# Even column split of the 1056 frames, with the final norm's row groups and their statistics buffer adapted to it

A Trainium2 kernel in raw Bass, reviewed for correctness before it was run.

## The reference

~~~python
import jax, jax.numpy as jnp
from jax import lax
import numpy as np
D_MODEL = 1024
BATCH = 1
SEQ = 1024
DEPTH = 2
DEC_BATCH = 1
DEC_SEQ = 32
PAST_LEN = 256
CHUNK = 64
N_AB_LAYERS = (DEPTH + 1) // 2
N_C_LAYERS = DEPTH // 2
A_WIDTH = D_MODEL // 2
B_WIDTH = D_MODEL // 2
B_GROUPS = 8
B_HEAD_DIM = B_WIDTH // B_GROUPS
GMLP_CHUNK = 128
CONV_A_WIDTH = 31
C_WIDTH = D_MODEL
CONV_C_WIDTH = 3
D_FF = 2816
CONV_F_WIDTH = 3
EPS = 1e-6
kernel_name = "hybrid_streaming_conv_gmlp_encoder_step"
def rmsnorm(x, g):
    xf = x.astype(jnp.float32)
    y = xf * lax.rsqrt(jnp.mean(xf * xf, axis=-1, keepdims=True) + EPS)
    return (y * g.astype(jnp.float32)).astype(x.dtype)
def layernorm(x, g, b):
    xf = x.astype(jnp.float32)
    mu = jnp.mean(xf, axis=-1, keepdims=True)
    xc = xf - mu
    y = xc * lax.rsqrt(jnp.mean(xc * xc, axis=-1, keepdims=True) + EPS)
    return (y * g.astype(jnp.float32) + b.astype(jnp.float32)).astype(x.dtype)
def causal_dwconv(x, past, w):
    width = w.shape[0]
    xp = jnp.concatenate([past.astype(x.dtype), x], axis=1)
    y = lax.conv_general_dilated(xp, w[:, None, :].astype(x.dtype), window_strides=(1,), padding="VALID",
                                 dimension_numbers=("NWC", "WIO", "NWC"), feature_group_count=x.shape[-1])
    return y, xp[:, xp.shape[1] - (width - 1):]
def chunk_mask(length):
    i = jnp.arange(length)
    return (i[None, :] // CHUNK) <= (i[:, None] // CHUNK)
def spatial_gating(u, v, ws, bs):
    bsz, t, _ = v.shape
    length = min(t, GMLP_CHUNK)
    n = t // length
    w = jnp.where(chunk_mask(length)[None], ws[:, :length, :length], 0.0)
    vc = v.reshape(bsz, n, length, B_GROUPS, B_HEAD_DIM)
    s = jnp.einsum("gij,bnjgd->bnigd", w, vc) + bs[:, :length].T[None, None, :, :, None]
    return u * s.reshape(bsz, t, B_WIDTH)
def mixer_ab(h, past_a, w_in, conv_w, conv_b, lna_g, lna_b, lnv_g, lnv_b, ws, bs, w_out):
    z = h @ w_in
    a_val, a_gate, u, v = jnp.split(z, [A_WIDTH, 2 * A_WIDTH, 2 * A_WIDTH + B_WIDTH], axis=-1)
    a = a_val * jax.nn.sigmoid(a_gate)
    a_conv, new_past_a = causal_dwconv(a, past_a, conv_w)
    a_out = jax.nn.silu(layernorm(a_conv + conv_b, lna_g, lna_b))
    v = layernorm(v, lnv_g, lnv_b)
    b_out = spatial_gating(u, v, ws, bs)
    y = jnp.concatenate([a_out, b_out], axis=-1) @ w_out
    return y, new_past_a, v
def mixer_c(h, past_c, w_in, conv_w, w_out):
    z = h @ w_in
    bg, cg, hx = jnp.split(z, 3, axis=-1)
    hc, new_past_c = causal_dwconv(cg * hx, past_c, conv_w)
    return (bg * hc) @ w_out, new_past_c
def conv_ffn(h, past_f, w_up, conv_w, w_down):
    z = h @ w_up
    g, up = jnp.split(z, 2, axis=-1)
    gc, new_past_f = causal_dwconv(g, past_f, conv_w)
    return (jax.nn.silu(gc) * up) @ w_down, new_past_f
def trunk(x, past_a, past_c, past_f, norm_mix, norm_ffn, norm_final, w_in_ab, conv_a_w, conv_a_b, ln_a_g, ln_a_b,
          ln_v_g, ln_v_b, ws_b, bs_b, w_out_ab, w_in_c, conv_c_w, w_out_c, w_up, conv_f_w, w_down):
    new_a, new_c, new_f, v_rows = [], [], [], []
    for l in range(DEPTH):
        h = rmsnorm(x, norm_mix[l])
        i = l // 2
        if l % 2 == 0:
            y, pa, v = mixer_ab(h, past_a[i], w_in_ab[i], conv_a_w[i], conv_a_b[i], ln_a_g[i], ln_a_b[i],
                                ln_v_g[i], ln_v_b[i], ws_b[i], bs_b[i], w_out_ab[i])
            new_a.append(pa)
            v_rows.append(v)
        else:
            y, pc = mixer_c(h, past_c[i], w_in_c[i], conv_c_w[i], w_out_c[i])
            new_c.append(pc)
        x = x + y
        h = rmsnorm(x, norm_ffn[l])
        y, pf = conv_ffn(h, past_f[l], w_up[l], conv_f_w[l], w_down[l])
        new_f.append(pf)
        x = x + y
    return rmsnorm(x, norm_final), jnp.stack(new_a), jnp.stack(new_c), jnp.stack(new_f), jnp.stack(v_rows)
def setup_inputs(seed: int = 0) -> dict:
    key = jax.random.key(seed)
    ks = jax.random.split(key, 24)
    nrm = jax.random.normal
    f32 = jnp.float32
    d = D_MODEL
    return {
        "x_prompt": nrm(ks[0], (BATCH, SEQ, d), f32),
        "x_sample": nrm(ks[1], (DEC_BATCH, DEC_SEQ, d), f32),
        "state_conv_a": 0.5 * nrm(ks[2], (N_AB_LAYERS, DEC_BATCH, CONV_A_WIDTH - 1, A_WIDTH), f32),
        "state_conv_c": nrm(ks[3], (N_C_LAYERS, DEC_BATCH, CONV_C_WIDTH - 1, C_WIDTH), f32),
        "state_ffn": nrm(ks[4], (DEPTH, DEC_BATCH, CONV_F_WIDTH - 1, D_FF), f32),
        "norm_mix": 1.0 + 0.05 * nrm(ks[5], (DEPTH, d), f32),
        "norm_ffn": 1.0 + 0.05 * nrm(ks[6], (DEPTH, d), f32),
        "norm_final": 1.0 + 0.05 * nrm(ks[7], (d,), f32),
        "w_in_ab": nrm(ks[8], (N_AB_LAYERS, d, 2 * A_WIDTH + 2 * B_WIDTH), f32) * d ** -0.5,
        "conv_a_w": nrm(ks[9], (N_AB_LAYERS, CONV_A_WIDTH, A_WIDTH), f32) * CONV_A_WIDTH ** -0.5,
        "conv_a_b": 0.02 * nrm(ks[10], (N_AB_LAYERS, A_WIDTH), f32),
        "ln_a_g": 1.0 + 0.05 * nrm(ks[11], (N_AB_LAYERS, A_WIDTH), f32),
        "ln_a_b": 0.02 * nrm(ks[12], (N_AB_LAYERS, A_WIDTH), f32),
        "ln_v_g": 1.0 + 0.05 * nrm(ks[13], (N_AB_LAYERS, B_WIDTH), f32),
        "ln_v_b": 0.02 * nrm(ks[14], (N_AB_LAYERS, B_WIDTH), f32),
        "ws_b": nrm(ks[15], (N_AB_LAYERS, B_GROUPS, GMLP_CHUNK, GMLP_CHUNK), f32) * GMLP_CHUNK ** -0.5,
        "bs_b": 1.0 + 0.05 * nrm(ks[16], (N_AB_LAYERS, B_GROUPS, GMLP_CHUNK), f32),
        "w_out_ab": nrm(ks[17], (N_AB_LAYERS, A_WIDTH + B_WIDTH, d), f32) * (A_WIDTH + B_WIDTH) ** -0.5,
        "w_in_c": nrm(ks[18], (N_C_LAYERS, d, 3 * C_WIDTH), f32) * d ** -0.5,
        "conv_c_w": nrm(ks[19], (N_C_LAYERS, CONV_C_WIDTH, C_WIDTH), f32) * CONV_C_WIDTH ** -0.5,
        "w_out_c": nrm(ks[20], (N_C_LAYERS, C_WIDTH, d), f32) * C_WIDTH ** -0.5,
        "w_up": nrm(ks[21], (DEPTH, d, 2 * D_FF), f32) * d ** -0.5,
        "conv_f_w": nrm(ks[22], (DEPTH, CONV_F_WIDTH, D_FF), f32) * CONV_F_WIDTH ** -0.5,
        "w_down": nrm(ks[23], (DEPTH, D_FF, d), f32) * D_FF ** -0.5,
    }
def reference(x_prompt, x_sample, state_conv_a, state_conv_c, state_ffn, norm_mix, norm_ffn, norm_final,
              w_in_ab, conv_a_w, conv_a_b, ln_a_g, ln_a_b, ln_v_g, ln_v_b, ws_b, bs_b, w_out_ab,
              w_in_c, conv_c_w, w_out_c, w_up, conv_f_w, w_down):
    bp = x_prompt.shape[0]
    dt = x_prompt.dtype
    past_a_p = [jnp.zeros((bp, CONV_A_WIDTH - 1, A_WIDTH), dt) for _ in range(N_AB_LAYERS)]
    past_c_p = [jnp.zeros((bp, CONV_C_WIDTH - 1, C_WIDTH), dt) for _ in range(N_C_LAYERS)]
    past_f_p = [jnp.zeros((bp, CONV_F_WIDTH - 1, D_FF), dt) for _ in range(DEPTH)]
    y_prompt, new_conv_a_prompt, new_conv_c_prompt, new_ffn_prompt, _ = trunk(
        x_prompt, past_a_p, past_c_p, past_f_p, norm_mix, norm_ffn, norm_final, w_in_ab, conv_a_w, conv_a_b,
        ln_a_g, ln_a_b, ln_v_g, ln_v_b, ws_b, bs_b, w_out_ab, w_in_c, conv_c_w, w_out_c, w_up, conv_f_w, w_down)
    past_a_s = [state_conv_a[i] for i in range(N_AB_LAYERS)]
    past_c_s = [state_conv_c[i] for i in range(N_C_LAYERS)]
    past_f_s = [state_ffn[l] for l in range(DEPTH)]
    y_sample, new_conv_a_sample, new_conv_c_sample, new_ffn_sample, new_gmlp_v_sample = trunk(
        x_sample, past_a_s, past_c_s, past_f_s, norm_mix, norm_ffn, norm_final, w_in_ab, conv_a_w, conv_a_b,
        ln_a_g, ln_a_b, ln_v_g, ln_v_b, ws_b, bs_b, w_out_ab, w_in_c, conv_c_w, w_out_c, w_up, conv_f_w, w_down)
    return (y_prompt, y_sample, new_conv_a_prompt, new_conv_a_sample, new_conv_c_prompt, new_conv_c_sample,
            new_ffn_prompt, new_ffn_sample, new_gmlp_v_sample)
_drawn_inputs = setup_inputs
def setup_inputs(seed=0):
    import zlib
    import numpy as np
    out = dict(_drawn_inputs(seed))
    spreads = {}
    factors = {'conv_a_b': 2.819, 'ln_a_b': 5.895, 'ln_v_b': 3.01}
    for name, (base, spread) in spreads.items():
        noise = np.random.default_rng([zlib.crc32(name.encode()), seed]).standard_normal(out[name].shape)
        drawn = base * np.exp(spread * noise) if base else spread * noise
        out[name] = __import__('jax').numpy.asarray(drawn.astype(out[name].dtype))
    for name, factor in factors.items():
        out[name] = (out[name] * factor).astype(out[name].dtype)
    return out
~~~

## The kernel before

This version passed the check below.

Parts that the change does not touch are left out, as marked.

~~~python
import numpy as np
import concourse.bass as bass
from concourse import mybir
from contextlib import ExitStack
F32 = mybir.dt.float32
F32R = mybir.dt.float32r
ALU = mybir.AluOpType
ACT = mybir.ActivationFunctionType
P = 128
D = 1024
SEQ = 1024
DEC = 32
DFF = 2816
AW = 512
TAPS_A = 31
EPS = 1e-6
KD = D // P
SAMPLE = SEQ
COLS = SEQ + DEC
CUTS = (0, 400, 800, COLS)
CH = CUTS[1]
REST = COLS - CUTS[2]
GAP = 2
GAP_COLS = COLS + GAP
ROW_TILES = 9
FF_TILES = DFF // P
FF_BLOCKS = FF_TILES // 2
SLAB = 8 * P
HA = TAPS_A - 1
A_COLS = HA + SEQ + HA + DEC
AO_COLS = A_COLS - HA
AO_SAMPLE = SEQ + HA
POOL_TAPS = 10
DVE_TAPS = TAPS_A - POOL_TAPS
_SIZES = [("gain", 5 * KD), ("conv_a_w", 4 * TAPS_A), ("conv_a_b", 4), ("ln_a_g", 4), ("ln_a_b", 4),
          ("ln_v_g", 4), ("ln_v_b", 4), ("state_a", 4 * HA), ("conv_c_w", KD * 3), ("state_c", KD * 2),
          ("conv_f_w", 2 * FF_TILES * 3), ("state_f", 2 * FF_TILES * 2)]
OFF = {}
_at = 0
for _name, _size in _SIZES:
    OFF[_name] = _at
    _at += _size
N_CONST = _at
AB_SLABS = 24
JOB_A = [0, 2, 4, 14]
JOB_V = [6, 7, 9, 11]
JOB_VT = [8, 10, 12, 13]
JOB_S = [16, 18, 20, 22]
JOB_DOWN_B = 24
JOB_DOWN_A = 32
AB_JOBS = 40
ROWS_STEP = 9
SPREAD_STEP = 21
FINAL_ROWS = [[(0, 100), (100, 100), (200, 100), (300, 100)], [(400, 100), (500, 100), (600, 100), (700, 100)],
              [(800, P), (928, P)]]
FINAL_STATS = sum(len(rows) for rows in FINAL_ROWS)
DVE_Y = 5
FF_SLABS = 6 * FF_BLOCKS
FF_JOBS = 12 * FF_BLOCKS
C_SLABS = 32
C_JOBS = 56
JOB0 = [0, AB_JOBS, AB_JOBS + FF_JOBS, AB_JOBS + FF_JOBS + C_JOBS]
SLAB0 = [0, AB_SLABS, AB_SLABS + FF_SLABS, AB_SLABS + FF_SLABS + C_SLABS]
N_SLABS = AB_SLABS + 2 * FF_SLABS + C_SLABS
N_JOBS = JOB0[3] + FF_JOBS
FINAL_JOB = N_JOBS - KD
assert FINAL_JOB % 2 == 0
def _jobs_after_slab():
    after = []
    for c in (0, 1, 2):
        after += [JOB_A[c] + 1, JOB_A[c] + 2]
    after += [j + 1 for j in JOB_V]
    after += [JOB_A[3] + 1, JOB_A[3] + 2]
    after += [j + 2 for j in JOB_S]
    after += [JOB_DOWN_B + 2 * (s + 1) for s in range(4)]
    after += [JOB_DOWN_A + 2 * (s + 1) for s in range(4)]
    for phase in (1, 2, 3):
        at = JOB0[phase]
        if phase == 2:
            steps = ([1] * 12 + [4] * 4) * 2
        else:
            steps = [1] * 4 + ([1] * 4 + [4, 4]) * (FF_BLOCKS - 1) + [4, 4]
        for s in steps:
            at += s
            after.append(at)
    return after
AFTER = _jobs_after_slab()
def evacuated(job):
    return job + 1 if isinstance(job, int) and job < JOB_V[0] else job - 7
POOL_SUMS = 3
DVE_SUMS = KD - POOL_SUMS - 1
ACT0 = [0, 8, 8 + FF_TILES, 8 + FF_TILES + KD]
CONV0 = [None, 0, FF_TILES, FF_TILES + KD]
def build(nc, x_in, slabs, consts_in, mix_in, bs_in, lnv_in, y_out, a_state, c_state, f_state, v_out):
    with ExitStack() as ctx:
        def sb(name, cols, dt=F32):
            return ctx.enter_context(nc.sbuf_tensor(name, [P, cols], dt))
        def sem(name):
            return ctx.enter_context(nc.semaphore(name))
        x = sb("x", KD * COLS)
        xg_hi = sb("xg_hi", KD * COLS, F32R)
        xg_lo = sb("xg_lo", KD * COLS, F32R)
        act_hi = sb("act_hi", 4 * COLS, F32R)
        act_lo = sb("act_lo", 4 * COLS, F32R)
        raw = sb("raw", 2 * SLAB)
        w_hi = sb("w_hi", 2 * SLAB, F32R)
        w_lo = sb("w_lo", 2 * SLAB, F32R)
        r_rows = sb("r_rows", COLS)
        sumsq = sb("sumsq", ROW_TILES * P)
        work = sb("work", 4 * A_COLS + 2 * COLS + 2 * AO_COLS)
        const = sb("const", N_CONST)
        ident = sb("ident", P)
        ones = sb("ones", 64)
        minus_half = sb("minus_half", FINAL_STATS)
        mean_sq = sb("mean_sq", FINAL_STATS)
        mean_sq_s = sb("mean_sq_s", 1)
        r_col = sb("r_col", FINAL_STATS)
        bn = sb("bn", ROW_TILES * 6)
        mv = sb("mv", ROW_TILES * 2)
        var_eps = sb("var_eps", ROW_TILES)
        rstd = sb("rstd", ROW_TILES)
        neg_mean = sb("neg_mean", ROW_TILES)
        conv_s = sb("conv_s", 4 * DEC)
        mix_bias = sb("mix_bias", P + DEC)
        new_a = sb("new_a", 4 * 2 * HA)
        new_c = sb("new_c", KD * 4)
        new_f = sb("new_f", 2 * FF_TILES * 4)
        psum = ctx.enter_context(nc.psum_tensor("psum", [P, 8, 512], F32))
        def cst(name, at, n=1):
            return const[:, bass.ds(OFF[name] + at, n)]
        x_t = x[:].rearrange("p (m n) -> p m n", m=KD)
        hi_t = xg_hi[:].rearrange("p (m n) -> p m n", m=KD)
        lo_t = xg_lo[:].rearrange("p (m n) -> p m n", m=KD)
        ah_t = act_hi[:].rearrange("p (m n) -> p m n", m=4)
        al_t = act_lo[:].rearrange("p (m n) -> p m n", m=4)
        def chunk(c):
            return slice(CUTS[c], CUTS[c + 1])
        GW = GAP_COLS + 2
        conv_in = [work[:, i * GW:(i + 1) * GW] for i in range(2)]
        conv_out = [work[:, (2 + i) * GW:(2 + i) * GW + GAP_COLS] for i in range(2)]
        factor = [work[:, (4 + i) * GW:(4 + i) * GW + COLS] for i in range(2)]
        prod = [work[:, (6 + i) * GW:(6 + i) * GW + COLS] for i in range(2)]
        a_in = [work[:, c * A_COLS:(c + 1) * A_COLS] for c in range(4)]
        a_out = [work[:, c * A_COLS:c * A_COLS + AO_COLS] for c in range(4)]
        tmp = [work[:, 4 * A_COLS + i * COLS:4 * A_COLS + (i + 1) * COLS] for i in range(2)]
        at = 4 * A_COLS + 2 * COLS
        tap_prod = [sumsq[:, 0:AO_COLS], work[:, at:at + AO_COLS]]
        conv_acc = psum[:, 6:8, :].rearrange("p a b -> p (a b)")
        square = [work[:, m * COLS:(m + 1) * COLS] for m in range(KD)]
        v_rows = x[:, 0:ROW_TILES * AW].rearrange("p (t f) -> p t f", t=ROW_TILES)
        at = ROW_TILES * AW
        mix_w = x[:, at:at + 8 * P].rearrange("p (g i) -> p g i", g=8)
        at += 8 * P
        mix_b = x[:, at:at + 4 * P].rearrange("p (c i) -> p c i", c=4)
        at += 4 * P
        lnv_g = x[0:DEC, at:at + AW]
        lnv_b = x[0:DEC, at + AW:at + 2 * AW]
        lnv = x[0:DEC, at:at + 2 * AW]
        assert at + 2 * AW <= KD * COLS - AO_COLS
        pool_sum = [x[:, KD * COLS - AO_COLS:KD * COLS], work[:, 4 * A_COLS + 2 * COLS + AO_COLS:]]
        gains_loaded = sem("gains_loaded")
        const_loaded = sem("const_loaded")
        x_loaded = [sem(f"x_loaded{m}") for m in range(KD)]
        mix_loaded = sem("mix_loaded")
        raw_loaded = [sem(f"raw_loaded{i}") for i in range(2)]
        weights_hi = sem("weights_hi")
        weights_ready = sem("weights_ready")
        consts_made = sem("consts_made")
        pad_cleared = sem("pad_cleared")
        tile_done = sem("tile_done")
        tile_evacuated = sem("tile_evacuated")
        xg_hi_ready = sem("xg_hi_ready")
        xg_ready = sem("xg_ready")
        square_ready = sem("square_ready")
        squares_summed = sem("squares_summed")
        stats_ready = sem("stats_ready")
        mean_sq_ready = sem("mean_sq_ready")
        r_col_ready = sem("r_col_ready")
        r_spread = sem("r_spread")
        r_ready = sem("r_ready")
        state_saved = sem("state_saved")
        history_set = sem("history_set")
        conv_tap = sem("conv_tap")
        factor_ready = sem("factor_ready")
        product_done = sem("product_done")
        act_hi_ready = sem("act_hi_ready")
        act_ready = sem("act_ready")
        act_free = sem("act_free")
        sigmoid_done = sem("sigmoid_done")
        glu_written = sem("glu_written")
        a_tap = sem("a_tap")
        a_tap_product = sem("a_tap_product")
        a_pool_sum = sem("a_pool_sum")
        a_conv_done = sem("a_conv_done")
        a_acc_s = sem("a_acc_s")
        early_sum = sem("early_sum")
        v_evacuated = sem("v_evacuated")
        mix_bias_ready = sem("mix_bias_ready")
        mix_times_r = sem("mix_times_r")
        ln_spread = sem("ln_spread")
        ln_copied = sem("ln_copied")
        x_scaled = sem("x_scaled")
        y_ready_pool = sem("y_ready_pool")
        a_rows_ready = sem("a_rows_ready")
        row_stats = sem("row_stats")
        row_moments = sem("row_moments")
        var_eps_set = sem("var_eps_set")
        var_ready = sem("var_ready")
        rstd_ready = sem("rstd_ready")
        neg_mean_ready = sem("neg_mean_ready")
        v_ready = sem("v_ready")
        v_sample_ready = sem("v_sample_ready")
        mask_set = sem("mask_set")
        a_scaled = sem("a_scaled")
        a_scaled_pool = sem("a_scaled_pool")
# ... lines 216 to 288 left out
        def _(pe):
# ... lines 290 to 294 left out
            def bank(pset, c):
                return psum[:, 3 * pset + c, 0:CUTS[c + 1] - CUTS[c]]
            def up_part(pset, slot, ks):
                last = None
# ... lines 299 to 485 left out
            def chunk_stats(c):
                pe.wait_ge(squares_summed, DVE_SUMS * (5 + c))
                for t, (at, rows) in enumerate(FINAL_ROWS[c]):
                    n = 4 * c + t
                    last = nc.tensor.matmul(psum[0:rows, 7, n:n + 1], sumsq[:, at:at + rows],
                                            ones[:, 0:1], start=True, stop=True)
                last.then_inc(stats_ready, 1)
            def chunk_spread(c):
                if c:
                    pe.wait_ge(r_ready, 8 + c)
                pe.wait_ge(r_col_ready, 5 + c)
                for t, (at, rows) in enumerate(FINAL_ROWS[c]):
                    at -= CUTS[c]
                    last = nc.tensor.matmul(psum[:, 6, at:at + rows],
                                            r_col[:, 4 * c + t:4 * c + t + 1].to_broadcast([P, P]),
                                            ident[:, 0:rows], start=True, stop=True)
                last.then_inc(r_spread, 1)
            for c in range(3):
                cols = chunk(c)
                width = CUTS[c + 1] - CUTS[c]
                for m in range(KD):
                    if c and m == 3:
# ... lines 508 to 523 left out
        def _(pool):
# ... lines 525 to 541 left out
            def r_of_frames(p):
                pool.wait_ge(mean_sq_ready, p + 1)
                nc.gpsimd.tensor_tensor(r_col[:, 0:ROW_TILES], mean_sq[:, 0:ROW_TILES], minus_half[:, 0:ROW_TILES],
                                        ALU.pow).then_inc(r_col_ready, 1)
            def pool_taps(c, first, end):
# ... lines 547 to 598 left out
            def chunk_r(c):
                pool.wait_ge(mean_sq_ready, 5 + c)
                n = slice(4 * c, 4 * c + len(FINAL_ROWS[c]))
                nc.gpsimd.tensor_tensor(r_col[:, n], mean_sq[:, n], minus_half[:, n], ALU.pow).then_inc(r_col_ready, 1)
            def chunk_y(c):
                cols = chunk(c)
# ... lines 605 to 623 left out
        def _(act):
# ... lines 625 to 681 left out
            def v_out_of_psum(c):
# ... lines 683 to 688 left out
                b = 3 * (job % 2)
                nc.scalar.activation(tmp[c % 2][:, 0:CUTS[2]].rearrange("p (c n) -> p c n", c=2),
                                     psum[:, b:b + 2, 0:CH], ACT.Copy)
                nc.scalar.activation(tmp[c % 2][:, chunk(2)], psum[:, b + 2, 0:REST],
# ... lines 693 to 739 left out
            ln_out_of_psum(1, 3)
            def a_silu(c):
                act.wait_ge(a_normed, c + 1)
                nc.scalar.activation(a_out[c], a_out[c], ACT.Silu, scale=cst("ln_a_g", c),
                                     bias=cst("ln_a_b", c)).then_inc(a_silu_done, 1)
            a_silu(0)
            a_silu(1)
            for c in range(4):
                if 1 <= c <= 2:
                    a_silu(c + 1)
                act.wait_ge(a_silu_done, c + 1)
                if c < 3:
                    act.wait_ge(act_free, c + 1)
                else:
                    act.wait_ge(tile_done, JOB_DOWN_A)
                nc.scalar.activation(ah_t[:, c, 0:SEQ], a_out[c][:, 0:SEQ], ACT.Copy)
                nc.scalar.activation(ah_t[:, c, SAMPLE:SAMPLE + DEC], a_out[c][:, AO_SAMPLE:AO_SAMPLE + DEC],
                                     ACT.Copy).then_inc(act_hi_ready, 1)
            for s in range(4):
                hi(21 + s)
                for m in (2 * s, 2 * s + 1):
                    make_xg(1, m, JOB_DOWN_A + m)
            def last_down(p, job, slab):
                hi(slab + 1)
                for m in range(4):
                    make_xg(p + 1, m, job + m)
                hi(slab + 2)
                for m in range(4, 8):
                    make_xg(p + 1, m, job + m)
            def ffn(p):
                job, slab, a0, t0 = JOB0[p], SLAB0[p], ACT0[p], CONV0[p]
                for q in range(2):
                    hi(slab + 1 + 2 * q)
                    hi(slab + 2 + 2 * q)
                    silu_gate(t0 + q, q)
                    hidden_hi(a0 + q, q, q)
                for i in range((FF_BLOCKS - 1) // 2):
                    for b in range(2):
                        for step in range(6):
                            n = slab + 5 + 6 * b + step
                            split_hi(i * 12 + n, n % 2, i * 24 + AFTER[n - 2])
                            f = 2 * b + step // 2
                            if step in (1, 3):
                                silu_gate(i * 4 + (t0 + 2 + f), f % 2)
                            if step in (2, 4):
                                f = 2 * b + step // 2 - 1
                                hidden_hi(i * 4 + (a0 + 2 + f), f % 2, (2 + f) % 4)
                if p < 3:
                    last_down(p, job + FF_JOBS - 8, slab + FF_SLABS - 2)
            ffn(1)
            for half in range(2):
                job, slab, a0 = JOB0[2] + 28 * half, SLAB0[2] + 16 * half, ACT0[2] + 4 * half
                for t in range(4):
                    hi(slab + 3 * t + 1)
                    hi(slab + 3 * t + 2)
                    hi(slab + 3 * t + 3)
                    hidden_hi(a0 + t, t % 2, t)
                hi(slab + 13)
                hi(slab + 14)
                if half == 0:
                    hi(slab + 15)
                    hi(slab + 16)
                else:
                    last_down(2, job + 20, slab + 14)
            ffn(3)
            hi(N_SLABS - 1)
            for c in range(3):
                cols = chunk(c)
                for m in range(KD):
                    act.wait_ge(tile_evacuated, evacuated(FINAL_JOB + KD * c + m))
                    nc.scalar.activation(square[m][:, cols], x_t[:, m, cols], ACT.Square).then_inc(square_ready, 1)
                    if m >= DVE_Y:
                        act.wait_ge(square_ready, KD * (4 + c) + m + 1)
                        nc.scalar.activation(x_t[:, m, cols], x_t[:, m, cols], ACT.Identity,
                                             scale=cst("gain", 4 * KD + m)).then_inc(x_scaled, 1)
        @block.vector
        def _(dve):
            def wide_banks(pset):
                return psum[:, 3 * pset:3 * pset + 2, 0:CH]
            def rest_bank(pset, at=0, end=REST):
                return psum[:, 3 * pset + 2, at:end]
            def wide(ap):
                return ap[:, 0:CUTS[2]].rearrange("p (c n) -> p c n", c=2)
            def times_r(job, pset, out):
                dve.wait_ge(tile_done, job + 1)
                dve.tensor_tensor(wide(out), wide_banks(pset), wide(r_rows), ALU.mult)
                dve.tensor_tensor(out[:, chunk(2)], rest_bank(pset), r_rows[:, chunk(2)],
                                  ALU.mult).then_inc(tile_evacuated, 1)
            def times_r_gapped(job, pset, g):
                prompt = SEQ - CUTS[2]
                dve.wait_ge(tile_done, job + 1)
                dve.tensor_tensor(wide(g[:, 2:]), wide_banks(pset), wide(r_rows), ALU.mult)
                dve.tensor_tensor(g[:, 2 + CUTS[2]:2 + SEQ], rest_bank(pset, 0, prompt), r_rows[:, CUTS[2]:SEQ], ALU.mult)
                dve.tensor_tensor(g[:, 2 + SAMPLE + GAP:2 + GAP_COLS], rest_bank(pset, prompt), r_rows[:, SAMPLE:COLS],
                                  ALU.mult).then_inc(tile_evacuated, 1)
            def late_squares(p, m, cols=slice(0, COLS)):
                n = DVE_SUMS * p
                dve.wait_ge(square_ready, KD * p + m + 1)
                if m > 5:
                    dve.wait_ge(squares_summed, n + m - 5)
                part = square[4][:, cols]
                dve.tensor_tensor(part, part, square[m][:, cols], ALU.add).then_inc(squares_summed, 1)
                if m == KD - 1:
                    dve.wait_ge(squares_summed, n + 3)
                    dve.wait_ge(early_sum, POOL_SUMS * (p + 1))
                    dve.tensor_tensor(sumsq[:, cols], sumsq[:, cols], part, ALU.add).then_inc(squares_summed, 1)
            def xg_low(p, m):
                dve.wait_ge(xg_hi_ready, KD * p + m + 1)
                dve.scalar_tensor_tensor(lo_t[:, m, :], x_t[:, m, :], cst("gain", p * KD + m),
                                         hi_t[:, m, :].bitcast(F32), ALU.mult,
                                         ALU.subtract).then_inc(xg_ready, 1)
            def clear_pad():
                dve.memset(sumsq[:, COLS:ROW_TILES * P], 0.0).then_inc(pad_cleared, 1)
            def add_down(job, pset, m, loaded=None):
                if loaded is not None:
                    dve.wait_ge(x_loaded[m], loaded)
                dve.wait_ge(tile_done, job + 1)
                dve.wait_ge(tile_evacuated, evacuated(job - 1))
                dve.tensor_tensor(wide(x_t[:, m, :]), wide_banks(pset), wide(x_t[:, m, :]), ALU.add)
                dve.tensor_tensor(x_t[:, m, chunk(2)], rest_bank(pset), x_t[:, m, chunk(2)],
                                  ALU.add).then_inc(tile_evacuated, 1)
            def last_down(p, job, pset):
                clear_pad()
                for m in range(KD):
                    add_down(job + m, (pset + m) % 2, m)
                    if m >= 1:
                        xg_low(p + 1, m - 1)
                    if m >= 6:
                        late_squares(p + 1, m - 1)
                xg_low(p + 1, KD - 1)
                late_squares(p + 1, KD - 1)
            def rms(p, tail):
                dve.wait_ge(stats_ready, p + 1)
                dve.tensor_scalar(mean_sq[:, 0:ROW_TILES], psum[:, tail, CH + 2:CH + 2 + ROW_TILES], 1.0 / D, EPS, ALU.mult,
                                  ALU.add).then_inc(mean_sq_ready, 1)
                dve.wait_ge(r_spread, p + 1)
                dve.tensor_copy(r_rows[:, 0:1024], psum[:, 6:8, :].rearrange("p a b -> p (a b)")).then_inc(r_ready, 1)
                dve.tensor_copy(r_rows[:, 1024:COLS],
                                psum[:, tail, CH + 30:CH + 30 + COLS - 1024]).then_inc(r_ready, 1)
                dve.wait_ge(r_ready, 2 * (p + 1))
            def conv3(t, par, w_at, w_name, state_at, state_name, new, new_at):
                g = conv_in[par]
                last_frames = g[:, 992:GAP_COLS + 2].rearrange("p (a b) -> p a b", b=34)[:, :, 32:34]
                dve.tensor_scalar(new[:, bass.ds(new_at, 4)].rearrange("p (a b) -> p a b", a=2), last_frames,
                                  1.0, None, ALU.mult).then_inc(state_saved, 1)
                dve.tensor_scalar(g[:, 2 + SEQ:2 + SEQ + GAP], cst(state_name, state_at, 2), 1.0, None,
                                  ALU.mult).then_inc(history_set, 1)
                dve.wait_ge(history_set, t + 1)
                dve.tensor_scalar(conv_out[par], g[:, 0:GAP_COLS], cst(w_name, w_at), None,
                                  ALU.mult).then_inc(conv_tap, 1)
                for k in (1, 2):
                    dve.wait_ge(conv_tap, t * 3 + k)
                    dve.scalar_tensor_tensor(conv_out[par], g[:, k:k + GAP_COLS], cst(w_name, w_at + k), conv_out[par],
                                             ALU.mult, ALU.add).then_inc(conv_tap, 1)
            def hidden_lo(a, par, slot):
                dve.wait_ge(act_hi_ready, a + 1)
                dve.tensor_tensor(al_t[:, slot, :], prod[par], ah_t[:, slot, :].bitcast(F32),
                                  ALU.subtract).then_inc(act_ready, 1)
            dve.wait_ge(gains_loaded, 16)
            clear_pad()
            dve.memset(mv[:], 0.0).then_inc(pad_cleared, 1)
            for m in range(KD):
                xg_low(0, m)
            for m in range(5, KD):
                late_squares(0, m)
            dve.wait_ge(squares_summed, DVE_SUMS)
            for c in range(4):
                dve.memset(a_in[c][:, 0:HA], 0.0).then_inc(glu_written, 1)
            dve.wait_ge(stats_ready, 1)
            dve.tensor_scalar(mean_sq_s[0:DEC, :], psum[0:DEC, 0, CH + 20:CH + 21], 1.0 / D, EPS, ALU.mult, ALU.add)
            rms(0, 0)
            def tap(c, k):
                acc_s = conv_s[:, c * DEC:(c + 1) * DEC]
                if k < DVE_TAPS:
                    w = cst("conv_a_w", c * TAPS_A + k)
                    src, src_s = a_in[c][:, k:k + SEQ], a_in[c][:, AO_SAMPLE + k:AO_SAMPLE + k + DEC]
                if k == 0:
                    dve.wait_ge(glu_written, 4 * (c + 2))
                    if c:
                        dve.wait_ge(a_conv_done, 2 * c)
                    b = cst("conv_a_b", c)
                    dve.tensor_scalar(conv_acc, src, w, b, ALU.mult, ALU.add).then_inc(a_tap, 1)
                    dve.tensor_scalar(acc_s, src_s, w, b, ALU.mult, ALU.add).then_inc(a_acc_s, 1)
                elif k < DVE_TAPS:
                    dve.wait_ge(a_tap, DVE_TAPS * c + k)
                    dve.scalar_tensor_tensor(conv_acc, src, w, conv_acc, ALU.mult, ALU.add).then_inc(a_tap, 1)
                    dve.wait_ge(a_acc_s, DVE_TAPS * c + k)
                    dve.scalar_tensor_tensor(acc_s, src_s, w, acc_s, ALU.mult, ALU.add).then_inc(a_acc_s, 1)
                else:
                    dve.wait_ge(a_tap, DVE_TAPS * (c + 1))
                    dve.wait_ge(a_acc_s, DVE_TAPS * (c + 1))
                    dve.wait_ge(a_pool_sum, (POOL_TAPS - 1) * (c + 1))
                    part = pool_sum[c % 2]
                    dve.tensor_tensor(a_out[c][:, 0:SEQ], conv_acc, part[:, 0:SEQ], ALU.add).then_inc(a_conv_done, 1)
                    dve.tensor_tensor(a_out[c][:, AO_SAMPLE:AO_SAMPLE + DEC], acc_s,
                                      part[:, AO_SAMPLE:AO_SAMPLE + DEC], ALU.add).then_inc(a_conv_done, 1)
            def taps(first, end):
                for step in range(first, end):
                    tap(step // (DVE_TAPS + 1), step % (DVE_TAPS + 1))
            def glu(c):
                a = a_in[c]
                dve.wait_ge(sigmoid_done, c + 1)
                dve.tensor_tensor(a[:, HA:HA + SEQ], tmp[0][:, 0:SEQ], tmp[1][:, 0:SEQ],
                                  ALU.mult).then_inc(glu_written, 1)
                dve.tensor_tensor(a[:, A_COLS - DEC:A_COLS], tmp[0][:, SAMPLE:SAMPLE + DEC],
                                  tmp[1][:, SAMPLE:SAMPLE + DEC], ALU.mult).then_inc(glu_written, 1)
                if c == 0:
                    dve.wait_ge(const_loaded, 16)
                dve.tensor_copy(a[:, HA + SEQ:HA + SEQ + HA], cst("state_a", c * HA, HA)).then_inc(glu_written, 1)
                dve.wait_ge(glu_written, 4 + 4 * c + 3)
                last_frames = a[:, 992:A_COLS].rearrange("p (a b) -> p a b", b=62)[:, :, 32:62]
                dve.tensor_copy(new_a[:, c * 2 * HA:(c + 1) * 2 * HA].rearrange("p (a b) -> p a b", a=2),
                                last_frames).then_inc(glu_written, 1)
            mv_t = mv[:].rearrange("p (t s) -> p t s", s=2)
            def row_moment(seen, t, rows):
                n = P if t < 8 else DEC
                dve.bn_stats(bn[0:n, 6 * t:6 * t + 6], rows).then_inc(row_stats, 1)
                dve.wait_ge(row_stats, seen + 1)
                dve.bn_aggr(mv[0:n, 2 * t:2 * t + 2], bn[0:n, 6 * t:6 * t + 6]).then_inc(row_moments, 1)
            def neg_mean_rstd(n):
                dve.wait_ge(rstd_ready, n)
                dve.scalar_tensor_tensor(neg_mean[:], mv_t[:, :, 0], -1.0, rstd[:], ALU.mult,
                                         ALU.mult).then_inc(neg_mean_ready, 1)
            def v_statistics():
                dve.wait_ge(v_evacuated, 8)
                dve.wait_ge(pad_cleared, 2)
                dve.wait_ge(var_eps_set, 1)
                for t in range(ROW_TILES):
                    row_moment(t, t, v_rows[0:P if t < 8 else DEC, t, :])
                dve.wait_ge(row_moments, ROW_TILES)
                dve.scalar_tensor_tensor(var_eps[:, 0:8], mean_sq[:, 0:8], EPS, mv_t[:, 0:8, 1], ALU.mult, ALU.add)
                dve.scalar_tensor_tensor(var_eps[0:DEC, 8:9], mean_sq_s[0:DEC, :], EPS, mv_t[0:DEC, 8:9, 1],
                                         ALU.mult, ALU.add).then_inc(var_ready, 1)
            def v_sample():
                dve.wait_ge(v_ready, ROW_TILES)
                dve.wait_ge(mix_loaded, 48)
                dve.tensor_tensor(lnv_g, lnv_g, v_rows[0:DEC, 8, :], ALU.mult).then_inc(v_sample_ready, 1)
                dve.wait_ge(v_sample_ready, 1)
                dve.tensor_tensor(lnv_g, lnv_g, lnv_b, ALU.add).then_inc(v_sample_ready, 1)
            def mixed(c):
                s = 3 * (JOB_S[c] % 2)
                g, b = cst("ln_v_g", c), cst("ln_v_b", c)
                dve.wait_ge(tile_done, JOB_S[c] + 1)
                dve.scalar_tensor_tensor(mix_bias[:, 0:P], psum[:, s + 2, DEC:DEC + P], b, mix_b[:, c, :],
                                         ALU.mult, ALU.add).then_inc(mix_bias_ready, 1)
                dve.scalar_tensor_tensor(mix_bias[:, P:P + DEC], psum[:, s + 2, DEC + P:2 * DEC + P], b,
                                         mix_b[:, c, 0:DEC], ALU.mult, ALU.add).then_inc(mix_bias_ready, 1)
                dve.wait_ge(mix_bias_ready, 2 * (c + 1))
                dve.scalar_tensor_tensor(tmp[1][:, 0:SEQ].rearrange("p (n i) -> p n i", i=P),
                                         psum[:, s:s + 2, :].rearrange("p a (b i) -> p (a b) i", i=P), g,
                                         mix_bias[:, 0:P].rearrange("p (a i) -> p a i", a=1).to_broadcast([P, 8, P]),
                                         ALU.mult, ALU.add)
                dve.scalar_tensor_tensor(tmp[1][:, SAMPLE:SAMPLE + DEC], psum[:, s + 2, 0:DEC], g,
                                         mix_bias[:, P:P + DEC], ALU.mult, ALU.add).then_inc(tile_evacuated, 1)
                dve.wait_ge(tile_evacuated, evacuated(JOB_S[c]))
                dve.tensor_tensor(tmp[1], tmp[1], r_rows[:], ALU.mult).then_inc(mix_times_r, 1)
            def gated_b(c):
                job = JOB_S[c] + 1
                dve.wait_ge(tile_done, job + 1)
                dve.wait_ge(mix_times_r, c + 1)
                dve.tensor_tensor(wide(tmp[0]), wide_banks(job % 2), wide(tmp[1]), ALU.mult)
                dve.tensor_tensor(tmp[0][:, chunk(2)], rest_bank(job % 2), tmp[1][:, chunk(2)],
                                  ALU.mult).then_inc(tile_evacuated, 1)
            def b_low(c):
                dve.wait_ge(act_hi_ready, c + 1)
                dve.tensor_tensor(al_t[:, c, :], tmp[0], ah_t[:, c, :].bitcast(F32),
                                  ALU.subtract).then_inc(act_ready, 1)
            times_r(0, 0, tmp[0])
            times_r(1, 1, tmp[1])
            glu(0)
            taps(0, 3)
            times_r(2, 0, tmp[0])
            taps(3, 9)
            times_r(3, 1, tmp[1])
            taps(9, 11)
            glu(1)
            taps(11, 14)
            times_r(4, 0, tmp[0])
            taps(14, 20)
            times_r(5, 1, tmp[1])
            taps(20, 22)
            glu(2)
            dve.wait_ge(mix_loaded, 48)
            dve.memset(mix_w[64:P, :, 0:64], 0.0).then_inc(mask_set, 1)
            taps(22, 51)
            v_statistics()
            taps(51, 53)
            neg_mean_rstd(1)
            times_r(14, 0, tmp[0])
            taps(53, 58)
            v_sample()
            times_r(15, 1, tmp[1])
            taps(58, 60)
            glu(3)
            for c in range(4):
                step = 60 + 6 * c
                mixed(c)
                taps(step, step + 5)
                gated_b(c)
                if c < 3:
                    taps(step + 5, step + 6)
                b_low(c)
            taps(83, 84)
            add_down(JOB_DOWN_B, 0, 0, loaded=32)
            taps(84, 4 * (DVE_TAPS + 1))
            add_down(JOB_DOWN_B + 1, 1, 1, loaded=32)
            for t in range(ROW_TILES):
                dve.wait_ge(a_rows_ready, t + 1)
                row_moment(ROW_TILES + t, t, psum[0:P if t < 8 else DEC, 6 + t % 2, :])
                m = (ROWS_STEP + t) // 4
                if (ROWS_STEP + t) % 4 == 3:
                    add_down(JOB_DOWN_B + m, m % 2, m, loaded=32)
            dve.wait_ge(row_moments, 2 * ROW_TILES)
            dve.tensor_scalar(var_eps[:], mv_t[:, :, 1], EPS, None, ALU.add).then_inc(var_ready, 1)
            neg_mean_rstd(2)
            def a_scale(c):
                dve.wait_ge(ln_copied, 1)
                dve.tensor_tensor(a_out[c], a_out[c], tap_prod[0], ALU.mult).then_inc(a_scaled, 1)
            def a_shift(c):
                if c < 2:
                    dve.wait_ge(a_scaled, c + 1)
# ... lines 1061 to 1164 left out
            def chunk_add(c, m):
# ... lines 1166 to 1168 left out
                dve.wait_ge(tile_evacuated, evacuated(FINAL_JOB - 1))
                dve.tensor_tensor(x_t[:, m, cols], psum[:, n % 6, 0:CUTS[c + 1] - CUTS[c]], x_t[:, m, cols],
                                  ALU.add).then_inc(tile_evacuated, 1)
            def chunk_mean_square(c):
                dve.wait_ge(stats_ready, 5 + c)
                rows = FINAL_ROWS[c][0][1]
                n = slice(4 * c, 4 * c + len(FINAL_ROWS[c]))
                dve.tensor_scalar(mean_sq[0:rows, n], psum[0:rows, 7, n], 1.0 / D, EPS, ALU.mult,
                                  ALU.add).then_inc(mean_sq_ready, 1)
            def chunk_r(c):
                dve.wait_ge(r_spread, 5 + c)
                dve.tensor_copy(r_rows[:, chunk(c)], psum[:, 6, 0:CUTS[c + 1] - CUTS[c]]).then_inc(r_ready, 1)
                dve.wait_ge(r_ready, 9 + c)
            def chunk_y(c, first, end):
# ... lines 1183 to 1206 left out
A_PLAN = {2: [(0, 0, 3)], 3: [(0, 3, 6)], 4: [(0, 6, 9)], 5: [(0, 9, 10), (1, 0, 3)], 6: [(1, 3, 6)],
          7: [(1, 6, 9)], 8: [(1, 9, 10), (2, 0, 3)], 9: [(2, 3, 6)], 10: [(2, 6, 8)], 11: [(2, 8, 10)],
          12: [(3, 0, 3)], 13: [(3, 3, 6)], 14: [(3, 6, 9)], 15: [(3, 9, 10)]}
def _pack(inputs):
# ... lines 1211 to 1262 left out
    lnv = np.tile(np.concatenate([i["ln_v_g"][0], i["ln_v_b"][0]])[None], (DEC, 1))
    return [("x_t", xt), ("slabs", slabs), ("consts", consts), ("mix", mix), ("bs", bs), ("lnv", lnv)]
_OUTS = [("y_t", (D, COLS)), ("a_state", (P, 4 * 2 * HA)), ("c_state", (P, KD * 4)),
         ("f_state", (P, 2 * FF_TILES * 4)), ("v_rows_out", (DEC, AW))]
def kernel(**inputs):
# ... lines 1268 to 1271 left out
    for name, a in _pack(inputs):
        a = np.ascontiguousarray(a)
        arrays[name] = a
        args.append(nc.dram_tensor(name, a.shape, mybir.dt.from_np(a.dtype), kind="ExternalInput").ap())
    for name, shape in _OUTS:
        args.append(nc.dram_tensor(name, shape, F32, kind="ExternalOutput").ap())
# ... lines 1278 to 1294 left out
~~~

## The change

The 1056 columns (1024 prompt frames and 32 sample frames) were cut into 400, 400 and 256. They are now cut into three equal pieces of 352, so every PSUM bank of a tile carries the same width and the last output chunk has the same size as the others. The final RMS norm groups each piece into four sets of 88 frames, which makes twelve statistics columns where there were ten. `mean_sq` is preset to 1.0 so that the rows that no 88-row group writes hold a finite value when the power is taken.

~~~diff
--- before.py
+++ after.py
@@ -16,9 +16,9 @@
 EPS = 1e-6
 KD = D // P
 SAMPLE = SEQ
 COLS = SEQ + DEC
-CUTS = (0, 400, 800, COLS)
+CUTS = (0, 352, 704, COLS)
 CH = CUTS[1]
 REST = COLS - CUTS[2]
 GAP = 2
 GAP_COLS = COLS + GAP
@@ -50,10 +50,9 @@
 JOB_DOWN_A = 32
 AB_JOBS = 40
 ROWS_STEP = 9
 SPREAD_STEP = 21
-FINAL_ROWS = [[(0, 100), (100, 100), (200, 100), (300, 100)], [(400, 100), (500, 100), (600, 100), (700, 100)],
-              [(800, P), (928, P)]]
+FINAL_ROWS = [[(CUTS[c] + 88 * t, 88) for t in range(4)] for c in range(3)]
 FINAL_STATS = sum(len(rows) for rows in FINAL_ROWS)
 DVE_Y = 5
 FF_SLABS = 6 * FF_BLOCKS
 FF_JOBS = 12 * FF_BLOCKS
@@ -896,8 +895,9 @@
                 dve.tensor_tensor(al_t[:, slot, :], prod[par], ah_t[:, slot, :].bitcast(F32),
                                   ALU.subtract).then_inc(act_ready, 1)
             dve.wait_ge(gains_loaded, 16)
             clear_pad()
+            dve.memset(mean_sq[:], 1.0)
             dve.memset(mv[:], 0.0).then_inc(pad_cleared, 1)
             for m in range(KD):
                 xg_low(0, m)
             for m in range(5, KD):
~~~

## The check

The check is the build for the chip, then a run in the instruction-level simulator with its race detector on. The run must end, and the outputs must be finite and agree with the reference within bounds. The ways it can end:

A. it passes
B. a data race: two accesses to the same memory (SBUF, PSUM or DRAM) that nothing orders, a PSUM bank conflict among them
C. a semaphore race: a wait that different increments can meet, or an increment or clear that is not ordered with a wait and can change what the wait sees
D. deadlock or hang: instructions wait on each other for ever, whether the build finds the cycle, the simulator stops, or the run times out
E. NaN or inf turns up in an output or on the way
F. wrong values: finite, but they differ from the reference by more than the check allows
G. a read of memory that was never written or still holds another tile's data, or an access out of bounds
H. the build refuses the kernel: no space, an operand or instruction that the hardware rules do not allow, or a check of the builder such as low-precision accumulation
I. the chip stops the program with an error

## The review, before the run

**Least trusted place: the statistics rows above 88.**
- `chunk_mean_square` writes only `mean_sq[0:rows, n]`, with rows = 88. Pool's `chunk_r` reads `mean_sq[:, n]` on all 128 partitions.
- `chunk_spread` then contracts all 128 partitions of `r_col` against `ident[:, 0:rows]`. A NaN in rows 88 to 127 would survive multiplication by zero and reach every output.
- Columns 0 to 8 were written on all partitions by `rms`, through `mean_sq[:, 0:ROW_TILES]`, so their stale values are positive and finite.
- Columns 9 to 11 have no such earlier writer. Under the old split, column 9 belonged to a full 128-row group.
- The new `dve.memset(mean_sq[:], 1.0)` covers these columns too; 1.0 to the power -0.5 is 1.0, and the identity multiplies it by zero. `minus_half` and `r_col` grow through `FINAL_STATS` = 12. The fill of `minus_half` is not shown and must cover the whole tensor.

**Order of the memset.**
- It carries no increment, so `pad_cleared` counts are unchanged.
- Later Vector writers of `mean_sq` come after `dve.wait_ge(squares_summed, DVE_SUMS)`. Later Vector instructions raise that semaphore.
- Pool reads only after `mean_sq_ready`, which is also raised by later Vector work. The kernel already relies on a later Vector increment covering an earlier unmarked instruction, as in `times_r`.

**PSUM columns.**
- Every tile bank now holds columns 0 to 351.
- The side data moves with `CH`: statistics at 354 to 362, the sample statistic at 372, and the spread tail at 382 to 413. All are past 352 and below 512, whichever of the three banks is `tail`, and the groups do not meet one another.
- `REST` = 352 stays below `CH + 2`, so the third bank is safe too.
- The mixing tiles use `psum[:, s:s + 2, :]` and columns 0 to 191 of the third bank, which do not depend on the cuts.

**Shapes.**
- `wide` takes 704 columns as 2 by 352, matching `wide_banks`. `chunk(2)` is 704 to 1055, which is 352 wide.
- In `times_r_gapped`, `prompt` = 320, so `rest_bank(pset, 0, 320)` fills `g[:, 706:1026]`. The remaining 32 columns fill `g[:, 1028:1060]`. Both match.

**Final chunks.**
- The row groups start at 0, 88, 176 and 264 inside each chunk, so together they fill exactly the 352 columns that `chunk_r` copies from bank 6.
- The statistics index reaches 11 in bank 7. M = 88 touches three quadrants, and only `psum[0:88]` is read back.
- Each `start=True` matmul there stands alone, so clearing written-bits harms no accumulation.

**Semaphores.**
- `chunk_stats` and `chunk_spread` increment once per chunk on the last matmul, so four groups instead of two in chunk 2 change no count.
- The waits 5 + c, 8 + c and 9 + c still match four `rms` phases plus three chunks.

**Reuse.**
- Final writes to `square`, `sumsq` and `r_rows` go by `chunk(c)`. With earlier cuts, every column is written in the same chunk as before or in a later one, so write-after-read margins against the reads of the earlier phases do not shrink.
- Bank rotation is still `n % 6`, with the same waits.

**Space.** The visible SBUF tensors total about 210,080 bytes per partition. The Trainium skill's SBUF page gives about 208 KiB usable, or 212,992 bytes. The three grown tensors add 24 bytes in all.

**Numerics.** The contraction order per output element is unchanged; only the free dimension is regrouped.

**Remaining doubt.** Undisplayed code might hold a literal 400 or 800, or a column offset that assumed 256 in the third bank. The visible code uses `CUTS`, `CH` and `REST` throughout. A bank collision that depends on the new matmul timing is unlikely, because the semaphore order is unchanged.

Chances: A 86%, B 4%, C 1%, D 1%, E 3%, F 2%, G 2%, H 1%, I 0%.

Forecast: A

## The result

The version passed the check. It also gave the right result on a Trainium2 chip.

## An earlier try

An earlier version of this change read memory that it had not written, or went out of bounds:

~~~text
RuntimeError: Attempt to read data for sbuf tensor mean_sq (id: 21) accessed memory that's partially uninitialized
~~~

From that version to this one:

~~~diff
--- before.py
+++ after.py
@@ -890,18 +890,19 @@
                     dve.wait_ge(conv_tap, t * 3 + k)
                     dve.scalar_tensor_tensor(conv_out[par], g[:, k:k + GAP_COLS], cst(w_name, w_at + k), conv_out[par],
                                              ALU.mult, ALU.add).then_inc(conv_tap, 1)
             def hidden_lo(a, par, slot):
                 dve.wait_ge(act_hi_ready, a + 1)
                 dve.tensor_tensor(al_t[:, slot, :], prod[par], ah_t[:, slot, :].bitcast(F32),
                                   ALU.subtract).then_inc(act_ready, 1)
             dve.wait_ge(gains_loaded, 16)
             clear_pad()
+            dve.memset(mean_sq[:], 1.0)
             dve.memset(mv[:], 0.0).then_inc(pad_cleared, 1)
             for m in range(KD):
                 xg_low(0, m)
             for m in range(5, KD):
                 late_squares(0, m)
             dve.wait_ge(squares_summed, DVE_SUMS)
             for c in range(4):
                 dve.memset(a_in[c][:, 0:HA], 0.0).then_inc(glu_written, 1)
             dve.wait_ge(stats_ready, 1)
~~~

## Which parts matter

Each of these was run through the same check:

- the change without its part at lines 20 to 20 (from `CUTS = (0, 400, 800, COLS)`) of the kernel before: gave wrong values ("output 0 (1, 1024, 1024): relative error 2.254e-02 (under 2e-2 is asked for); farthest at (0, 757, 377): -4.386168003082275 for -3.7928307056427 / output 1 (1, 32, 1024): relative error 9.945e-07 (under 2e-2 is asked for); farthest at (0, 5, 218): 0.45507100224494934 for 0.45506593585014343 / output 2 (1, 1, 30, 512): relative error 5.167e-07 (under 2e-2 is asked for); farthest at (0, 0, 24, 25): -1.921051025390625 for -1.9210541248321533")
- the change without its part at lines 54 to 55 (from `FINAL_ROWS = [[(0, 100), (100, 100), (200, 100), (300, 100)], [(400, 1`) of the kernel before: failed with a data race ("RaceCondition: Single-core race (core 0) / WRITE(sumsq) without proper synchronization with prior op READ(sumsq) which is PE instruction #13713, but this WRITE is only synchronized with PE instructions through #13703. / Prior Instruction I-14864 :  PE Matmult out=[dt.float32@psum_set+3587:[[4096, 100], [1, 1]]] in=[dt.float32@ones_set:[[64, 128], [1, 1]], dt.float32@sumsq_set+300:[[1152, 128], [1, 100]]] start_tensor_calc=True stop_tensor_calc=True tile_size=(128, 128) tile_position=(0, 0)  update:S[stats_ready]++1")
- the change without its part at lines 900 to 900 (from `dve.memset(mv[:], 0.0).then_inc(pad_cleared, 1)`) of the kernel before: read memory that it had not written, or went out of bounds ("RuntimeError: Attempt to read data for sbuf tensor mean_sq (id: 21) accessed memory that's partially uninitialized")

## Why

**Statistics rows above 88.** `chunk_mean_square` writes only `mean_sq[0:rows, n]`, and `rows` is now 88 in every chunk. Pool's `chunk_r` reads `mean_sq[:, n]` on all 128 partitions. `chunk_spread` then contracts all 128 rows of `r_col` against `ident[:, 0:rows]`.

Under the old split, columns 8 and 9 belonged to chunk 2, whose groups had 128 rows, so they were fully written. Columns 0 to 7 had 100 rows, and `rms` had already filled the rest through `mean_sq[:, 0:ROW_TILES]`, which is columns 0 to 8. With twelve columns, rows 88 to 127 of columns 9 to 11 have no such writer.

The memset is that writer. The earlier try and the run without the memset both stopped with "accessed memory that's partially uninitialized" on `mean_sq`.

The value and the place count too. If `minus_half` holds -0.5, as its name says, 1.0 gives 1.0, and the zeros of the identity remove it. A preset of 0.0 would give infinity and then infinity times zero (not run). A memset after `rms(0, 0)` could overwrite live statistics (not run).

**Order of the memset.** It carries no increment of its own. It stands before later Vector instructions that raise `pad_cleared` and `mean_sq_ready`, and Pool waits for `mean_sq_ready`. The race detector accepted this.

**Row groups tied to the cuts.** `FINAL_ROWS` now starts each group at `CUTS[c] + 88 * t`, and 4 times 88 is 352. So the statistics of a chunk read exactly the `sumsq` columns of that chunk.

The run with the new cuts and the old rows raced. The reported matmul writes PSUM element 3587, which is 7 * 512 + 3: bank 7, n = 3, hence c = 0 and t = 3. It reads `sumsq` from 300 to 399, while chunk 1 begins at 352. Disjoint columns, rather than a semaphore, therefore keep the next chunk's write clear of that read.

The opposite half also fails. With the old cuts and the new formula, the groups of chunk 0 cover frames 0 to 351 of its 0 to 399, and those of chunk 1 cover 400 to 751 of its 400 to 799. `chunk_r` copies the chunk's full width from bank 6, so frames 352 to 399 and 752 to 799 take whatever the bank held. The run gave a relative error of 2.254e-02 on output 0, with the farthest element at frame 757, inside the second gap. Output 1, the sample, was right, since chunk 2 was covered. The leftovers were finite; they were probably an earlier spread, but no run shows their source.

**PSUM side data.** Tile banks now end at column 351. `rms` reads statistics at 354 to 362 and the tail at 382 to 413; the sample statistic is at 372. Because these offsets follow `CH`, they moved with the cut. The third bank grew from 256 to 352 columns, and 352 is still below `CH + 2`. A leftover literal offset below 352 would have shared columns with tile data (not run).

**Not settled.** The parts that are left out are vouched for only by the pass and the chip run as a whole. No run isolates the memset's value, its position or the PSUM offsets.

## On a chip

The version also gave the right result on a Trainium2 chip, so for this run the simulator's pass carried over. Nothing shown tells what the chip would have computed from the unwritten `mean_sq` rows without the memset, since the runs that show that read stopped with the simulator's error.

## The review in hindsight

The forecast was right. The deciding step was: "Columns 9 to 11 have no such earlier writer." It came from setting the 88 rows written by `chunk_mean_square` against the 128 rows read by `chunk_r`, and the 9 columns filled by `rms` against the 12 now in use. The run without the memset stopped on `mean_sq`, as that count implies.

One statement was too wide: a NaN there "would survive multiplication by zero and reach every output". Columns 9 to 11 belong to chunk 2 with t = 1 to 3, so only frames 792 to 1055 of the final result would have been touched. In the runs, the simulator also refused the read itself before any NaN could travel.

The review found that the row groups fill exactly the columns copied from bank 6. It did not say that the same match keeps one chunk's statistics reads off the next chunk's `sumsq` writes, which the run with the old row groups showed to be necessary with the waits as they stand.

## What to carry to other kernels

When a regrouping makes a write cover fewer partitions, compare it with every reader that still takes all partitions, column by column, and find the earlier writer of the remainder; new columns may have none. When work is cut into chunks, check the starts and the lengths of every table of sub-ranges against the same cut list (here the starts follow `CUTS`, but 88 is a literal that fits only a width of 352): here ranges that ran past a cut raced with the next chunk, and ranges that fell short left frames with wrong values. Where consecutive chunks are kept apart only by disjoint columns, a change of boundary is a change of synchronization.
